# A change to a kernel

A Trainium2 kernel in raw Bass. Each change is traced through the code before it is run; then its result is given, and at the end why.

## The inputs

From the reference program:

~~~python
D_MODEL = 1024
BATCH = 1
SEQ = 512
DEPTH = 1
D_HEAD = 64
NSA_HEADS = 8
NSA_KV_HEADS = 2
NSA_GROUP = NSA_HEADS // NSA_KV_HEADS
D_NSA = NSA_HEADS * D_HEAD
D_KV = NSA_KV_HEADS * D_HEAD
N_BRANCH = 3
N_GATES = NSA_HEADS * N_BRANCH
CMP_BLOCK = 32
CMP_STRIDE = 16
CMP_HIDDEN = 256
SEL_BLOCK = 64
SEL_TOPK = 16
WINDOW = 512
Q_BLOCK = 64
GMLP_GROUPS = 8
GMLP_GROUP_DIM = 64
D_GMLP = GMLP_GROUPS * GMLP_GROUP_DIM
CHUNK = 128
D_MIX = D_NSA + D_GMLP
D_PROJ = D_NSA + 6 * D_KV + N_GATES + 2 * D_GMLP
SPLITS = (D_NSA, D_NSA + D_KV, D_NSA + 2 * D_KV, D_NSA + 3 * D_KV, D_NSA + 4 * D_KV, D_NSA + 5 * D_KV, D_NSA + 6 * D_KV, D_NSA + 6 * D_KV + N_GATES)
REL_BUCKETS = 32
REL_MAX_DIST = 128
D_FF = 2816
CONV_WIDTH = 3
EPS = 1e-6
NEG_INF = -1e30
FORCED_SCORE = 1e4
_first_inputs = first_inputs
_narrow_inputs = first_inputs
CHUNK_2 = 64
QBLOCK = 128
PLE_DIM = 256
N_BRANCH_2 = 4
GDN_HEADS = 4
GDN_HEAD_DIM = 128
GDN_WIDTH = GDN_HEADS * GDN_HEAD_DIM
GDN_CONV = 4
def setup_inputs(seed=0):
    out = dict(first_inputs(seed))
    for name, value in second_inputs(seed + 1).items():
        if name != "x":
            out[name + "_2"] = value
    for name, value in third_inputs(seed + 2).items():
        if name != "x":
            out[name + "_3"] = value
    return out
def setup_inputs(seed=0):
    import zlib
    import numpy as np
    out = dict(_drawn_inputs(seed))
    spreads = {}
    factors = {'q_norm': 3.35,
     'k_norm_cmp': 6.739,
     'k_norm_slc': 4.752,
     'k_norm_win': 4.772,
     'cmp_b1_k': 8.0,
     'dt_bias_2': 3.95,
     'ctx_3': 8.0,
     'c_ctx_3': 6.907,
     'b_ada_3': 8.0,
     'attn_norm_w_3': 8.0,
     'q_norm_w_3': 8.0,
     'kv_norm_w_3': 8.0,
     'w_uq_3': 8.0,
     'w_ukv_3': 8.0,
     'lambda_q1_3': 8.0,
     'lambda_k1_3': 8.0,
     'lambda_q2_3': 8.0,
     'lambda_k2_3': 8.0,
     'subln_w_3': 29.269,
     'w_out_3': 2.673,
     'ffn_norm_w_3': 8.0,
     'router_w_3': 3.185,
     'router_b_3': 56.843,
     'w1_3': 3.167,
     'b1_3': 50.243,
     'w2_3': 3.01,
     'b2_3': 200.0}
    for name, (base, spread) in spreads.items():
        noise = np.random.default_rng([zlib.crc32(name.encode()), seed]).standard_normal(out[name].shape)
        drawn = base * np.exp(spread * noise) if base else spread * noise
        out[name] = jnp.asarray(drawn.astype(out[name].dtype))
    for name, factor in factors.items():
        out[name] = (out[name] * factor).astype(out[name].dtype)
    return out
~~~

## The kernel

This version passes the check below. Parts that the changes do not touch are left out, as marked.

~~~python
import math
from contextlib import ExitStack, contextmanager
import numpy as np
import concourse.bass as bass
from concourse import mybir
F32 = mybir.dt.float32
F32R = mybir.dt.float32r
I32 = mybir.dt.int32
U32 = mybir.dt.uint32
ALU = mybir.AluOpType
ACT = mybir.ActivationFunctionType
AX_X = mybir.AxisListType.X
P = 128
T = 512
TT = T // P
D = 1024
KD = D // P
BANK = 512
# ... lines 19 to 21 left out
NSA_HEADS, NSA_GROUPS, DH = 8, 2, 64
CMP_BLOCK, CMP_STRIDE, CMP_HIDDEN = 32, 16, 256
NCMP = (T - CMP_BLOCK) // CMP_STRIDE + 1
CMP_PAIRS = CMP_BLOCK * DH // P
REL_BUCKETS, REL_MAX_DIST = 32, 128
STRIP = T + 3 * P
# ... lines 28 to 37 left out
TA = T + CTX
DIFF_HEADS, MLA_HEADS = 4, 4
LAM_INIT = 0.8 - 0.6 * math.exp(0.0)
# ... lines 41 to 44 left out
    def __init__(self, nc, ctx, dram):
        self.nc, self.ctx, self.dram = nc, ctx, dram
        self.psum = ctx.enter_context(nc.psum_tensor("psum", [P, 8 * BANK], F32))
        self.byte_of = {}
    @contextmanager
    def tensor(self, name, shape, dtype=F32):
        with self.nc.sbuf_tensor(name, shape, dtype) as t:
            self.byte_of[t.name] = self.nc.sbuf_base - 4 * math.prod(shape[1:])
            yield t
    def keep(self, name, shape, dtype=F32):
        return self.ctx.enter_context(self.tensor(name, shape, dtype))
    def over(self, name, ap, shape):
        at = self.byte_of[ap.tensor.name] + 4 * ap.offset
        return self.nc.alloc_sbuf_tensor_at(name, shape, F32R, offset=at)
    def bank(self, n, width=BANK):
        return self.psum[:, n * BANK:n * BANK + width]
    def c(self, name):
        at, n = CONST_AT[name]
        return self.const[:, at:at + n]
    def p(self, name, n=None):
        at, width = PARAM_AT[name]
# ... lines 66 to 70 left out
            def sb(what, shape, dtype=F32):
                return ctx.enter_context(self.tensor(f"{name}_{what}", shape, dtype))
            def sem(what):
                sems.append(nc.alloc_semaphore(f"{name}_{what}"))
                return sems[-1]
# ... lines 76 to 79 left out
    def __init__(self, eng, sem):
        self.eng, self.sem, self.n = eng, sem, 0
    def then(self, instruction):
        self.n = self.n + 1
        instruction.then_inc(self.sem, 1)
    def settle(self):
        self.eng.wait_ge(self.sem, self.n)
    def do(self, instruction):
        self.then(instruction)
        self.settle()
def wait_apart(eng, sem, count, passed):
    eng.wait_ge(sem, count)
    eng.sem_inc(passed, 1)
def at(ap, n):
    if isinstance(n, int):
        return ap[:, n, :]
    return ap[:, bass.ds(n, 1), :].rearrange("p a n -> p (a n)")
# ... lines 97 to 121 left out
    pairs, grid = DH // 4, 64
# ... lines 123 to 145 left out
    half = REL_BUCKETS // 2
# ... lines 147 to 150 left out
    rows = np.zeros((P, SKEW), np.float32)
    rows[bucket, np.arange(SKEW)] = dist >= 0
    rows[REL_BUCKETS] = dist < 0
    return rows
def places(named):
    found, n = {}, 0
    for name, a in named.items():
        found[name] = (n, a.shape[1])
        n += a.shape[1]
    return found, n
CONST_AT, CONST_N = places(constants())
# ... lines 162 to 170 left out
PARAM_AT, PARAM_N = {}, 0
# ... lines 172 to 174 left out
def feature_norm(k, name, groups, matrix, scale, eps, shift=None, memory=()):
    nc = k.nc
    results = [o for _, out, _ in groups for o in out]
# ... lines 178 to 183 left out
        squared, summed, rooted, turned, scaled, shifted, stored = (
            sem(x) for x in ("squared", "summed", "rooted", "turned", "scaled", "shifted", "results_stored"))
# ... lines 186 to 188 left out
                def _(sp):
                    for n, place in enumerate(memory):
                        sp.wait_ge(scaled, n + 1)
                        sp.dma_start(place, results[n]).then_inc(stored, 16)
                    sp.wait_ge(stored, 16 * len(memory))
# ... lines 194 to 234 left out
    rows = G * parts
# ... lines 236 to 241 left out
        squared, summed, rooted, cleared, picked, turned, spread, scaled = (sem(x) for x in (
            "squared", "summed", "rooted", "rows_cleared", "columns_picked", "turned", "spread", "scaled"))
        with nc.Block() as block:
            @block.gpsimd
            def _(pool):
                pool.memset(rstd[:, :], 0.0).then_inc(cleared, 1)
                pool.tensor_copy(column[:, :].rearrange("p (n m) -> p n m", n=rows),
                                 k.c("ident")[:, 0:rows].unsqueeze(2).broadcast_to([P, rows, P // parts])).then_inc(picked, 1)
# ... lines 250 to 289 left out
    def __init__(self, leading, rest):
        self.leading, self.rest = leading, rest
class Section:
    def __init__(self, weights, units, kc, source, finish, engine, chunks=4, width=T, by_tokens=False, rows=P, spent=False, split=True):
        self.weights, self.units, self.kc, self.source = weights, units, kc, source
        self.finish, self.engine, self.chunks = finish, engine, chunks
        self.width, self.by_tokens, self.rows, self.spent = width, by_tokens, rows, spent
# ... lines 297 to 306 left out
        lo, hi = self.cuts[c]
# ... lines 308 to 311 left out
    pairs = (units - 1) // 2
# ... lines 313 to 317 left out
        pairs = 0
# ... lines 319 to 329 left out
        landed0.append([list(x) for x in lands])
# ... lines 331 to 344 left out
        apart = {}
# ... lines 346 to 418 left out
            def take(eng, q, s, u, slot, turn):
                for j in range(s.chunks):
                    eng.wait_ge(ready[slot], turn * s.chunks + done0[q][slot] + j + 1)
                    s.finish(eng, u * s.chunks + j, k.bank(4 * slot + j, s.width)[0:s.rows, :]).then_inc(emptied[slot], 1)
# ... lines 423 to 474 left out
def activates_to(dst, func, bias=None):
# ... lines 476 to 478 left out
        return eng.activation(at(dst, n), ps, func, bias=col(bias, n))
    return finish
def head_copies(dst, src):
    return [(dst[h * DH:(h + 1) * DH, h, :], src[h * DH:(h + 1) * DH, :]) for h in range(2)]
class Unit:
    def __init__(self, products, keys, bias, gate, tiles, out, group, opens, closes):
        self.products, self.keys, self.bias, self.gate = products, keys, bias, gate
        self.tiles, self.out, self.group, self.opens, self.closes = tiles, out, group, opens, closes
def attention(k, name, rounds, copies, units, results, padded=(), gating=False, joined=False):
    nc = k.nc
    sequence = [u for slot in range(2) for u in units(slot)]
    N = len(sequence)
    U = N // 2
    wide = max(u.keys for u in sequence) > BANK
    score_buffers, turn_buffers = (2, 1) if wide else (4, 2)
    keys_max = max(u.keys for u in sequence)
    G = max(u.group for u in sequence) + 1
    n_copies = len(copies(0, 0))
    LAG = 2 if wide else 3
    AHEAD = LAG + 1
    def group(n):
        return (n // U) * G + sequence[n].group
# ... lines 501 to 505 left out
    with k.stage(name) as (sb, sem):
        masked_sb = sb("masked", [P, AHEAD, keys_max])
        probs = sb("probs", [P, AHEAD, keys_max])
        top, total, inverse = (sb(x, [P, AHEAD]) for x in ("top", "total", "inverse"))
        diag = sb("diag", [P, AHEAD, P])
        turned_sb = sb("turned", [P, 2, -(-keys_max // P) * P])
        scored, masked, exped, inverted, weighed, turned, copied, taken, passed, cleared = (sem(x) for x in (
            "scores_ready", "scores_masked", "probs_ready", "sums_inverted", "weights_ready",
            "probs_turned", "probs_copied", "results_taken", "waits_passed", "padding_cleared"))
        staged, summed = ([sem(f"{x}{slot}") for slot in range(2)] for x in ("operands_staged", "values_summed"))
        def scores_bank(n, keys):
            at = n % score_buffers * (4 // score_buffers) * BANK
            return k.psum[:, at:at + keys]
# ... lines 519 to 521 left out
        def out_bank(g):
            return k.psum[:, (6 + g % 2) * BANK:(6 + g % 2) * BANK + P]
# ... lines 524 to 529 left out
        with nc.Block() as block:
            @block.gpsimd
            def _(pool):
                for place in padded:
                    pool.memset(place, 0.0).then_inc(cleared, 1)
# ... lines 535 to 608 left out
                            dve.tensor_scalar(diag[:, b, :], k.c("ident"), inverse[:, b:b + 1], u.gate,
                                              ALU.mult, ALU.mult).then_inc(weighed, 1)
# ... lines 611 to 621 left out
            def _(act):
                def body(i):
                    for step in range(N + LAG):
                        if step < N:
                            u, b = sequence[step], step % AHEAD
                            if step >= AHEAD:
                                act.wait_ge(turned, i * N + step - AHEAD + 1)
                            act.wait_ge(masked, i * N + step + 1)
                            act.activation(probs[:, b, 0:u.keys], masked_sb[:, b, 0:u.keys], ACT.Exp, scale=-1.0,
                                           bias=top[:, b:b + 1], accum_out=total[:, b:b + 1]).then_inc(exped, 1)
                        v = step - LAG
                        if v in copied_units:
                            u, c = sequence[v], copy_of(v)
                            b = c % 2
                            if c >= 2:
                                act.wait_ge(summed[(c - 2) // (C // 2)], i * (C // 2) + (c - 2) % (C // 2) + 1)
                            act.wait_ge(turned, i * N + v + 1)
                            rows = max(keys for _, keys, _ in u.tiles)
# ... lines 640 to 645 stand in the diff
        landed = sem("inputs_landed")
        with nc.Block() as block:
            @block.sync
            def _(sp):
                sp.dma_start(k.x[:, :, :], k.dram["xT"].rearrange("(k p) t -> p k t", p=P)).then_inc(landed, 16)
                sp.dma_start(k.param[:, :], k.dram["params"]).then_inc(landed, 16)
                sp.wait_ge(landed, 48)
            @block.scalar
            def _(act):
                act.dma_start(k.const[:, :], k.dram["consts"]).then_inc(landed, 16)
def bias_strips(k, strips):
    nc = k.nc
    rows = P
    skewed = nc.dram_tensor("bias_skewed", (NSA_HEADS, P * (SKEW + 1)), F32, kind="Internal").ap()
    with k.stage("strips") as (sb, sem):
        bias = sb("rel_bias", [rows, NSA_HEADS])
# ... lines 662 to 664 left out
        landed, filled, spreaded, ready, copied, back = (sem(x) for x in (
# ... lines 666 to 718 left out
            def _(sp):
                for dst, src in pairs:
                    sp.dma_start(dst, src).then_inc(moved, 16)
                sp.wait_ge(moved, 16 * len(pairs))
def compress(k, raw_kc, raw_vc, k_cmp, v_cmp):
    nc = k.nc
    N = NSA_GROUPS * NCMP
    with k.stage("compress") as (sb, sem):
        pairs = [sb(f"pairs_{x}", [P, NSA_GROUPS, T]) for x in "kv"]
# ... lines 728 to 733 left out
        cleared, placed, hidden, kept, turned, gelued, outs, copied, last_landed = (sem(x) for x in (
            "ends_cleared", "blocks_ready", "hidden_ready", "hidden_kept", "hidden_turned", "hidden_gelued", "outputs_ready",
            "outputs_copied", "second_weights_landed"))
        raw_landed, landed = ([sem(f"{x}_{y}_landed") for y in "kv"] for x in ("pairs", "weights"))
        raws = (raw_kc, raw_vc)
        with nc.Block() as block:
# ... lines 740 to 752 left out
            def _(pool):
                for n in range(2):
                    pool.memset(pairs[n][:, :, T - 1:T], 0.0).then_inc(cleared, 1)
# ... lines 756 to 781 left out
            def _(dve):
                for n in range(2):
                    dve.wait_ge(raw_landed[n], 16 * 2 * NSA_GROUPS)
                    for j in range(CMP_PAIRS):
                        dve.tensor_scalar(blocks[n][:, j, :].rearrange("p (g n) -> p g n", g=NSA_GROUPS),
                                          pairs[n][:, :, 2 * j:2 * j + CMP_STRIDE * (NCMP - 1) + 1:CMP_STRIDE],
                                          k.p(f"cmp_pe_{'kv'[n]}")[:, j:j + 1], None, ALU.add).then_inc(placed, 1)
# ... lines 789 to 791 left out
                dve.wait_ge(outs, 1)
                dve.tensor_copy(k_cmp[:, :, :].rearrange("p g n -> p (g n)"), k.bank(0, N)).then_inc(copied, 1)
                for g in range(NSA_GROUPS):
                    dve.wait_ge(outs, 2 + g)
                    dve.tensor_copy(v_cmp[0:NCMP, g, :], k.psum[0:NCMP, (1 + g) * BANK:(1 + g) * BANK + DH]
                                    ).then_inc(copied, 1)
            @block.scalar
            def _(act):
                for n in range(2):
                    for c in range(2):
                        b = 2 * n + c
                        act.wait_ge(turned, b + 1)
# ... lines 804 to 841 stand in the diff
    with k.stage("sgu") as (sb, sem):
        w = sb("w", [P, G, P])
        gain = sb("gain", [P, T])
        b = sb("b", [P, G // 2, P])
# ... lines 846 to 850 left out
        landed, masked, squared, rooted, turned, scaled, mixed, biased, gated = (sem(x) for x in (
            "inputs_landed", "w_masked", "v_squared", "v_rooted", "rstd_ready", "v_scaled", "z_ready", "z_biased",
            "results_ready"))
        with nc.Block() as block:
            @block.sync
            def _(sp):
                sp.dma_start(w[:, :, :], k.dram["sgu_wT"].rearrange("j (g i) -> j g i", g=G)).then_inc(landed, 16)
                sp.dma_start(gain[:, :], k.dram["sgu_norm"][0:1, :].broadcast_to([P, T])).then_inc(landed, 16)
# ... lines 859 to 903 left out
    units = FF_CHUNKS
# ... lines 905 to 911 left out
        gate = sb("gate", [P, 2, T])
        hidden = sb("hidden", [P, 2, T])
        landed, masked, split, ready, based, tapped, silued, timed, kept, done = ([sem(f"{x}{i}") for i in range(2)] for x in (
            "weights_landed", "weights_masked", "weights_split", "sums_ready", "last_tap", "taps_added", "gate_ready",
            "hidden_ready", "hidden_masked", "unit_done"))
# ... lines 917 to 1054 left out
        summed, centered = sem("summed"), sem("centered")
        with k.nc.Block() as block:
            @block.tensor
            def _(pe):
                for m, s in enumerate(srcs):
                    last = pe.matmul(k.bank(0), k.c("ones"), s, start=(m == 0), stop=(m == n - 1))
                last.then_inc(summed, 1)
            @block.vector
            def _(dve):
                dve.wait_ge(summed, 1)
                for s in srcs:
                    dve.scalar_tensor_tensor(s, k.bank(0), -1.0 / (n * P), s, ALU.mult, ALU.add).then_inc(centered, 1)
# ... lines 1067 to 1076 left out
        gate = sb("gate", [P, 2, T])
        part = sb("part", [P, 2, T])
        landed, masked, split, ready, opened, timed, added = ([sem(f"{x}{i}") for i in range(2)] for x in (
            "weights_landed", "weights_masked", "weights_split", "sums_ready", "gate_ready", "gated", "added"))
# ... lines 1081 to 1161 left out
def rates(k, raw, g, beta, log_f):
    nc = k.nc
    H, F = GDN_HEADS, 8
    W = H + F
    with k.stage("rates") as (sb, sem):
        bias = sb("bias", [P, 2 * H + F])
        y, mag, e, s, s2, p = (sb(x, [P, TT, W]) for x in ("y", "mag", "e", "s", "s2", "p"))
        rate = sb("rate", [P, H])
        landed, biased, exped, own, other = (sem(x) for x in (
            "biases_landed", "y_ready", "exp_ready", "vector_steps", "scalar_steps"))
        with nc.Block() as block:
            @block.sync
            def _(sp):
                sp.dma_start(bias[:, :], k.dram["rate_biases"][0:1, :].broadcast_to([P, 2 * H + F])).then_inc(landed, 16)
# ... lines 1176 to 1211 left out
        summed, copied, moved, filled = (sem(x) for x in ("sums_ready", "rows_copied", "rows_moved", "ones_filled"))
        with nc.Block() as block:
            @block.tensor
            def _(pe):
                for n in range(TT):
                    last = pe.matmul(k.psum[0:H, n * P:T], log_f[:, n, :], k.c("upto")[:, 0:T - n * P],
                                     start=(n == 0), stop=(n == TT - 1))
                last.then_inc(summed, 1)
            @block.vector
            def _(dve):
                dve.wait_ge(summed, 1)
                dve.tensor_copy(row[:, 0, :], k.psum[0:H, 0:T]).then_inc(copied, 1)
                dve.tensor_scalar(row[:, 1, :], k.psum[0:H, 0:T], -1.0, None, ALU.mult).then_inc(copied, 1)
            @block.gpsimd
            def _(pool):
                pool.memset(f_query[:, :, :], 1.0).then_inc(filled, 1)
                pool.memset(f_key[:, :, :], 1.0).then_inc(filled, 1)
# ... lines 1229 to 1237 left out
    nc, pairs = k.nc, 4
    M = 4
    first = [0, BANK, 2 * BANK, BANK + 3 * P]
# ... lines 1241 to 1244 left out
        qs, ks, vs = sb("q", [P, 2, 2, T]), sb("k", [P, 2, T]), sb("v", [P, 2, TT, P])
        mag, soft, att = (sb(x, [P, 2, COLS]) for x in ("mag", "softplus", "att"))
        scored, absed, exped, logged, added, soft_ready, summed, weighed, valued, cleared = (sem(x) for x in (
            "scores_ready", "magnitudes", "exps", "logs", "softplus_added", "softplus_ready", "sums_ready",
            "weights_ready", "values_summed", "padding_cleared"))
        staged, taken = ([sem(f"{x}{slot}") for slot in range(2)] for x in ("operands_staged", "results_taken"))
# ... lines 1251 to 1260 left out
            def _(pool):
                pool.memset(qs[:, :, :, :], 0.0).then_inc(cleared, 1)
# ... lines 1263 to 1343 left out
                    def take(slot):
                        dve.wait_ge(valued, i * M + 2 * slot + 2)
                        dst = at(out, 2 * i + slot)
                        dve.tensor_tensor(dst, k.bank(6 + slot), dst, ALU.mult).then_inc(taken[slot], 1)
# ... lines 1348 to 1362 left out
        def sb(what, shape):
            return ctx.enter_context(k.tensor(f"fox_{what}", shape, F32))
# ... lines 1365 to 1388 left out
def delta_rule(k, qkv, g, beta, out):
# ... lines 1390 to 1419 left out
            def mask(name):
                return k.c(name)[:, 0:P].unsqueeze(1).broadcast_to([P, H, P])
# ... lines 1422 to 1585 left out
    with k.stage("delta_scan") as (sb, sem):
# ... lines 1587 to 1591 left out
        N = T // C
        with nc.Block() as block:
            @block.gpsimd
            def _(pool):
                pool.memset(state[:, 0, :, :], 0.0).then_inc(cleared, 1)
# ... lines 1597 to 1687 left out
            def _(dve):
                for out, a, b in triples:
                    dve.tensor_tensor(out, a, b, ALU.mult).then_inc(done, 1)
# ... lines 1691 to 1693 left out
        def sb(what, shape, stack=ctx):
            return stack.enter_context(k.tensor(f"second_{what}", shape, F32))
# ... lines 1696 to 1728 left out
            def _(sp):
                sp.dma_start(per_layer[:, :, :], k.dram["pT"].rearrange("(c p) t -> p c t", p=P)).then_inc(landed, 16)
                sp.wait_ge(landed, 16)
# ... lines 1732 to 1741 left out
        def sb(what, shape):
            return ctx.enter_context(k.tensor(f"second_{what}", shape, F32))
# ... lines 1744 to 1765 left out
                def _(dve):
                    for n in range(4):
                        dve.tensor_tensor(wide[:, n, pad:pad + T], wide[:, n, pad:pad + T], lin[:, n, :],
                                          ALU.mult).then_inc(opened_, 1)
                @block.gpsimd
                def _(pool):
                    pool.memset(wide[:, :, 0:pad], 0.0).then_inc(cleared, 1)
# ... lines 1773 to 1802 left out
def lay_out_second(i, a, p):
# ... lines 1804 to 1812 left out
    gates = units_of(w[:, 7696:], 1)
# ... lines 1814 to 1822 left out
def modulation(k, mod):
    nc = k.nc
    with ExitStack() as ctx:
# ... lines 1826 to 1832 left out
        with k.stage("ada_turn") as (sb, sem):
            turned, biased = sem("turned"), sem("biased")
            with nc.Block() as block:
                @block.tensor
                def _(pe):
                    for n in range(6 * KD):
                        last = pe.transpose(k.psum[:, 2 * n:2 * n + 2], rows[:, n * P:(n + 1) * P], k.c("ident")[0:2, 0:2])
                    last.then_inc(turned, 1)
                @block.vector
                def _(dve):
# ... lines 1843 to 1849 stand in the diff
        own, summed, exped = sem("vector_steps"), sem("sums_ready"), sem("exps_ready")
        lam = k.p("lambdas")
        with nc.Block() as block:
            @block.vector
            def _(dve):
                step = Steps(dve, own)
                step.then(dve.tensor_tensor(prod[:, 0:1], lam[:, 0:1], lam[:, 1:2], ALU.mult))
                step.then(dve.tensor_tensor(prod[:, 1:2], lam[:, 2:3], lam[:, 3:4], ALU.mult))
                for n, (part, stream, weight) in enumerate(((1, 0, "attn_norm_w"), (1, 1, "attn_norm_w"), (4, 0, "ffn_norm_w"))):
                    step.then(dve.scalar_tensor_tensor(gains[:, n, :], mod[:, part * KD:(part + 1) * KD, stream], 1.0,
                                                       k.p(weight), ALU.add, ALU.mult))
# ... lines 1861 to 1867 stand in the diff
                pe.matmul(k.bank(0, 2), k.c("ones"), prod[:, :], start=True, stop=True).then_inc(summed, 1)
            @block.scalar
            def _(act):
                act.wait_ge(summed, 1)
                act.activation(exps[:, :], k.bank(0, 2), ACT.Exp).then_inc(exped, 1)
def rotate(k, name, pairs):
    nc = k.nc
    with k.stage(name) as (sb, sem):
        turn, keep = sb("turned", [P, 2, T]), sb("kept", [P, 2, T])
        swapped, own, done = sem("swapped"), sem("vector_steps"), sem("rotated")
        with nc.Block() as block:
            @block.tensor
            def _(pe):
                for n, (_, x) in enumerate(pairs):
                    if n >= 2:
                        pe.wait_ge(own, 2 * (n - 1))
                    pe.matmul(k.bank(n % 2), k.c("rope_swap"), x, start=True, stop=True).then_inc(swapped, 1)
            @block.vector
            def _(dve):
                for n, (out, x) in enumerate(pairs):
                    dve.wait_ge(swapped, n + 1)
                    if n >= 2:
                        dve.wait_ge(done, n - 1)
                    dve.tensor_tensor(turn[:, n % 2, :], k.bank(n % 2), k.c("rope_sin"), ALU.mult).then_inc(own, 1)
# ... lines 1892 to 1898 stand in the diff
            return stack.enter_context(k.tensor(f"third_{what}", shape, F32))
        dq, dk, dv = sb("dq", [P, 4, T]), sb("dk", [P, 4, TA]), sb("dv", [P, TA // P, 4 * P])
        cq, ckv, kr = sb("cq", [P, 2, T]), sb("ckv", [P, 1, TA]), sb("kr", [P, 1, TA])
        zeros = sb("zeros", [P, TA])
        with ExitStack() as inputs:
            hc = sb("ctx_normed", [P, KD, CTX], inputs)
            with ExitStack() as raw:
                cx = sb("ctx", [P, KD, CTX], raw)
                with k.stage("ctx_in") as (sb2, sem):
# ... lines 1908 to 1910 left out
                        def _(sp):
                            sp.dma_start(cx[:, :, :], d["ctxT"].rearrange("(k p) t -> p k t", p=P)).then_inc(landed, 16)
                            sp.wait_ge(landed, 16)
                        @block.gpsimd
                        def _(pool):
                            pool.memset(zeros[:, :], 0.0).then_inc(cleared, 1)
# ... lines 1917 to 1938 left out
            ], room={"parts": [mix]})
        rotate(k, "rope_diff", [(dq[:, n, :], dq[:, n, :]) for n in range(4)]
               + [(dk[:, n, CTX:TA], dk[:, n, CTX:TA]) for n in range(4)] + [(kr[:, 0, CTX:TA], kr[:, 0, CTX:TA])])
        halves = [(0, BANK), (BANK, TA)]
        feature_norm(k, "latent_norm", [([cq[:, n, :] for n in range(2)], [cq[:, n, :] for n in range(2)],
# ... lines 1944 to 1962 stand in the diff
        kn, mv = dk, dv
        def queries(eng, n, ps):
            return eng.activation(qn[:, n, :] if n < 4 else qr[:, n - 4, :], ps, ACT.Copy, scale=scale)
        def shifted(finish, first):
            return lambda eng, n, ps: finish(eng, n + first, ps)
        project(k, "proj3b", [
# ... lines 1969 to 1972 left out
            Section(d["w3_uk"], 1, 1, ckv[:, :, CTX:TA], lambda eng, n, ps: eng.activation(kn[:, n, CTX:TA], ps, ACT.Copy),
                    "scalar"),
            Section(d["w3_uv"], 1, 1, ckv, lambda eng, n, ps: eng.activation(mv[:, n, :], ps, ACT.Copy), "scalar",
                    chunks=3, by_tokens=True),
            Section(d["w3_uv"], 1, 1, ckv[:, :, 3 * P:TA], lambda eng, n, ps: eng.activation(mv[:, 3 + n, :], ps, ACT.Copy),
# ... lines 1978 to 1999 stand in the diff
    tokens_of = table[P:(B + 1) * P, :].rearrange("(b p) one -> b (p one)", p=P)
    with k.stage("route") as (sb, sem):
        top, ids = sb("top", [P, TT, 8]), sb("ids", [P, TT, 8], U32)
        idf, neg = sb("ids_f", [P, TT, 8]), sb("neg", [P, TT])
        ex, total, inv = sb("exps", [P, TT, K]), sb("total", [P, TT]), sb("inverse", [P, TT])
# ... lines 2005 to 2010 left out
        own, exped, ranked, started, ended, mapped, filled, scattered, loaded, cast, turned = (sem(x) for x in (
# ... lines 2012 to 2064 left out
            def _(act):
                act.wait_ge(own, 12)
                for t in range(TT):
                    act.activation(ex[:, t, :], top[:, t, 0:K], ACT.Exp, bias=neg[:, t:t + 1],
                                   accum_out=total[:, t:t + 1]).then_inc(exped, 1)
# ... lines 2070 to 2104 left out
            def _(sp):
                sp.wait_ge(own, 12)
                sp.dma_start(tokens_of, fill[:, :]).then_inc(filled, 16)
                sp.wait_ge(scattered, 16 * TT * K)
                sp.dma_start(row_i[:, :], tokens_of).then_inc(loaded, 16)
def experts(k, rows, row_of, block_expert, bias_parts, results):
    nc, d = k.nc, k.dram
    UNITS, HALVES, LOADS, LEADING = 4, 12, 6, 4
    HALF, WIDE = 2 * P, KD // 2 * BANK
    INVERSE = 1.0 / SWIGLU_ALPHA
    SILU_LIMIT = SWIGLU_ALPHA * LIMIT / (1.0 + math.exp(-SWIGLU_ALPHA * LIMIT))
    with k.stage("experts") as (sb, sem):
# ... lines 2117 to 2158 left out
        with nc.Block() as block:
# ... lines 2160 to 2273 left out
                    def mask(h):
                        act.wait_ge(landed[h], b * 16 + 16)
                        act.wait_ge(consumed, b * HALVES + h + HALVES - LEADING + 1)
                        act.copy(leading[h % LEADING], place(ring, h)).then_inc(masked, 1)
# ... lines 2278 to 2317 left out
            def _(dve):
# ... lines 2319 to 2368 left out
                for u in range(UNITS):
                    dve.tensor_tensor(pick[0:2 * UNITS, u, :], k.c("ident")[0:2 * UNITS, 2 * u:2 * u + 1].broadcast_to([2 * UNITS, P]),
                                      k.c("ident")[0:2 * UNITS, 2 * u + 1:2 * u + 2].broadcast_to([2 * UNITS, P]),
                                      ALU.add).then_inc(picked, 1)
                split_x(0, 0)
                blocks(dve, body)
def third_block(k):
    nc, d = k.nc, k.dram
    with ExitStack() as ctx:
# ... lines 2378 to 2389 stand in the diff
                        mod[:, bass.ds(n + first, 1), 0:1].rearrange("p a b -> p (a b)")
                    return eng.scalar_tensor_tensor(at(k.x, n), ps, g, at(k.x, n), ALU.mult, ALU.add)
                return finish
            project(k, "out3", [Section(d["w_out_3"], 2, KD, mix, gated_residual(2 * KD), "vector", spent=True)])
# ... lines 2394 to 2396 left out
        gate = sb("gate", [P, TT, TOP_K])
        dest = sb("dest", [P, TT, TOP_K], I32)
        by_expert = sb("gate_by_expert", [EXPERTS, T])
        rows = nc.dram_tensor("token_rows", (T + 1, D), F32, kind="Internal").ap()
        results = nc.dram_tensor("expert_rows", ((SLOTS_MAX + 2) * P, D), F32, kind="Internal").ap()
        residual = nc.dram_tensor("residual_kept", (P, KD * T), F32, kind="Internal").ap()
        bias_parts = nc.dram_tensor("bias_parts", (EXPERTS, 2 * 4, BANK), F32, kind="Internal").ap()
        with ExitStack() as routing:
            row_of = sb("row_of", [P, SLOTS_MAX + 2], I32, routing)
            block_expert = sb("block_expert", [1, SLOTS_MAX + 3], I32, routing)
            with ExitStack() as deciding:
                logits, bias = sb("logits", [P, TT, EXPERTS], F32, deciding), sb("router_b", [P, EXPERTS], F32, deciding)
# ... lines 2409 to 2418 left out
def token_rows(k, rows, bias, bias_parts, residual):
    nc = k.nc
    with k.stage("token_rows") as (sb, sem):
        by_token, zero = sb("by_token", [P, TT, D]), sb("zero", [1, D])
        b1, b1_leading, b1_rest = sb("b1", [P, BANK]), sb("b1_leading", [P, BANK], F32R), sb("b1_rest", [P, BANK], F32R)
        turned, copied, cleared, stored, b1_landed, b1_raised, b1_masked, b1_split = (sem(x) for x in (
# ... lines 2425 to 2464 left out
def combine(k, results, gate, dest, by_expert, mod, residual):
    nc = k.nc
    with k.stage("combine") as (sb, sem):
# ... lines 2468 to 2472 left out
        N = TT * TOP_K
        with nc.Block() as block:
            @block.sync
            def _(sp):
                sp.dma_start(b2[:, :], k.dram["b2_3"]).then_inc(landed, 16)
                sp.dma_start(k.x[:, :, :].rearrange("p k t -> p (k t)"), residual).then_inc(back, 16)
# ... lines 2479 to 2594 left out
def kernel(**inputs):
# ... lines 2596 to 2599 left out
    dram = {n: nc.dram_tensor(f"in_{n}", v.shape, F32, kind="ExternalInput").ap() for n, v in arrays.items()}
    dram["out"] = nc.dram_tensor("out", (D, T), F32, kind="ExternalOutput").ap()
# ... lines 2602 to 2604 left out
~~~

## The check

Each version is built for the chip and then run in the instruction-level simulator with its race detector on. The run must end, and the outputs must be finite and agree with the reference within bounds. A version can fail by a data race, a semaphore race, a deadlock, NaN or inf, wrong values, a read of memory that it has not written, or a refusal by the build. The simulator fills memory that was never written with NaN and refuses most reads of bytes that still belong to an earlier tile.

## Change 1, to the kernel above

~~~diff
--- before.py
+++ after.py
@@ -640,6 +640,172 @@
                             act.copy(turned_sb[0:rows, b, 0:len(u.tiles) * P],
                                      turned_bank(v)[0:rows, 0:len(u.tiles) * P]).then_inc(copied, 1)
                 loop(act, body)
+class Pair:
+    def __init__(self, products, keys, biases, gate, tiles, outs, group, opens, closes):
+        self.products, self.keys, self.biases, self.gate = products, keys, biases, gate
+        self.tiles, self.outs, self.group, self.opens, self.closes = tiles, outs, group, opens, closes
+def paired_attention(k, name, pairs, results, joined=False, apart=False):
+    nc = k.nc
+    NP = len(pairs)
+    wide = max(u.keys for u in pairs) > BANK
+    LAG, HELD = (1, 1) if wide else (2, 2)
+    DEEP = LAG + 1
+    keys_max = max(u.keys for u in pairs)
+    moves = [(p, hs) for p in range(NP) for hs in (((0,), (1,)) if apart else ((0, 1),))]
+    per = len(moves) // NP
+    groups = []
+    for p, hs in moves:
+        g = pairs[p].group[hs[0]]
+        if g not in groups:
+            groups.append(g)
+    def group(e):
+        p, hs = moves[e]
+        return groups.index(pairs[p].group[hs[0]])
+    with k.stage(name) as (sb, sem):
+        masked_sb = sb("masked", [P, DEEP, 2, keys_max])
+        probs = sb("probs", [P, DEEP, 2, keys_max])
+        top, total, inverse = (sb(x, [P, DEEP, 2]) for x in ("top", "total", "inverse"))
+        diag = sb("diag", [P, DEEP, 2, P])
+        turned_sb = sb("turned", [P, 2, 2 * BANK])
+        scored, masked, exped, inverted, gated, weighed, turned, copied, summed, taken, passed = (sem(x) for x in (
+            "scores_ready", "scores_masked", "probs_ready", "sums_inverted", "inverses_gated", "weights_ready", "probs_turned",
+            "probs_copied", "values_summed", "results_taken", "waits_passed"))
+        def scores_bank(p, h, keys):
+            first = (2 * h if wide else 2 * (p % HELD) + h) * BANK
+            return k.psum[:, first:first + keys]
+        def turned_at(h):
+            return (4 + (h if not (apart or joined) else 0)) * BANK
+        def out_bank(g):
+            return k.psum[:, (6 + g % 2) * BANK:(6 + g % 2) * BANK + P]
+        with nc.Block() as block:
+            @block.tensor
+            def _(pe):
+                def scores(p):
+                    u = pairs[p]
+                    if p >= HELD:
+                        pe.wait_ge(masked, 2 * (p - HELD + 1))
+                    last = {}
+                    for m, (lefts, rights) in enumerate(u.products):
+                        for lo in range(0, u.keys, BANK):
+                            hi = min(lo + BANK, u.keys)
+                            for h in range(2):
+                                last[h] = pe.matmul(scores_bank(p, h, u.keys)[:, lo:hi], lefts[h], rights[h][:, lo:hi],
+                                                    start=(m == 0), stop=(m == len(u.products) - 1))
+                    for h in range(2):
+                        last[h].then_inc(scored, 1)
+                def turn(e):
+                    p, hs = moves[e]
+                    u, b = pairs[p], p % DEEP
+                    pe.wait_ge(weighed, p + 1)
+                    if e:
+                        pe.wait_ge(copied, e)
+                    for h in hs:
+                        for n, (lo, keys, _) in enumerate(u.tiles):
+                            last = pe.matmul(k.psum[0:keys, turned_at(h) + n * P:turned_at(h) + (n + 1) * P],
+                                             probs[:, b, h, lo:lo + keys], diag[:, b, h, :],
+                                             start=(not joined or (h == 0 and n % (BANK // P) == 0)),
+                                             stop=(not joined or h == 1), skip_group_check=joined)
+                    last.then_inc(turned, 1)
+                def values(e):
+                    p, hs = moves[e]
+                    u, g = pairs[p], group(e)
+                    pe.wait_ge(copied, e + 1)
+                    if u.opens and g >= 2:
+                        pe.wait_ge(taken, g - 1)
+                    for n, (_, keys, of) in enumerate(u.tiles):
+                        for h in hs if not joined else (0,):
+                            at_h = 0 if apart or joined else h * BANK
+                            last = pe.matmul(out_bank(g)[u.outs[h][0]:u.outs[h][1], :], of[h],
+                                             turned_sb[0:keys, e % 2, at_h + n * P:at_h + (n + 1) * P],
+                                             start=(u.opens and n == 0), stop=(u.closes and n == len(u.tiles) - 1))
+                    last.then_inc(summed, 1)
+                for step in range(NP + LAG + 1):
+                    if step < NP:
+                        scores(step)
+                    v, w = step - LAG, step - LAG - 1
+                    if apart:
+                        if 0 <= v < NP:
+                            turn(2 * v)
+                        if 0 <= w:
+                            values(2 * w + 1)
+                        if 0 <= v < NP:
+                            turn(2 * v + 1)
+                            values(2 * v)
+                    else:
+                        if 0 <= v < NP:
+                            turn(v)
+                        if 0 <= w:
+                            values(w)
+            @block.vector
+            def _(dve):
+                def mask(p):
+                    u, b = pairs[p], p % DEEP
+                    for h in range(2):
+                        if p >= DEEP:
+                            dve.wait_ge(exped, 2 * (p - DEEP) + h + 1)
+                        wait_apart(dve, scored, 2 * p + h + 1, passed)
+                        dve.tensor_tensor_reduce(masked_sb[:, b, h, 0:u.keys], scores_bank(p, h, u.keys), u.biases[h],
+                                                 -1.0, 3.0e38, ALU.add, ALU.min, top[:, b, h:h + 1]).then_inc(masked, 1)
+                def weigh(p):
+                    u, b = pairs[p], p % DEEP
+                    dve.wait_ge(exped, 2 * p + 2)
+                    dve.reciprocal(inverse[:, b, :], total[:, b, :]).then_inc(inverted, 1)
+                    dve.wait_ge(inverted, p + 1)
+                    if u.gate is not None:
+                        dve.tensor_tensor(inverse[:, b, :], inverse[:, b, :], u.gate, ALU.mult).then_inc(gated, 1)
+                        dve.wait_ge(gated, p + 1)
+                    if p >= DEEP:
+                        dve.wait_ge(turned, per * (p - DEEP + 1))
+                    dve.tensor_tensor(diag[:, b, :, :], k.c("ident").unsqueeze(1).broadcast_to([P, 2, P]),
+                                      inverse[:, b, :].unsqueeze(2).broadcast_to([P, 2, P]), ALU.mult).then_inc(weighed, 1)
+                def take(e):
+                    p, hs = moves[e]
+                    if not pairs[p].closes:
+                        return
+                    dve.wait_ge(summed, e + 1)
+                    dve.tensor_copy(results(pairs[p].group[hs[0]]), out_bank(group(e))).then_inc(taken, 1)
+                for step in range(NP + LAG + 2):
+                    if step < NP:
+                        mask(step)
+                    v = step if wide else step - 1
+                    if 0 <= v < NP:
+                        weigh(v)
+                    x = step - LAG - 2
+                    if 0 <= x < NP:
+                        for e in range(per * x, per * x + per):
+                            take(e)
+            @block.scalar
+            def _(act):
+                def exp(p, h):
+                    u, b = pairs[p], p % DEEP
+                    if p >= DEEP:
+                        act.wait_ge(turned, per * (p - DEEP + 1))
+                    act.wait_ge(masked, 2 * p + h + 1)
+                    act.activation(probs[:, b, h, 0:u.keys], masked_sb[:, b, h, 0:u.keys], ACT.Exp, scale=-1.0,
+                                   bias=top[:, b, h:h + 1], accum_out=total[:, b, h:h + 1]).then_inc(exped, 1)
+                def copy(e):
+                    p, _ = moves[e]
+                    u = pairs[p]
+                    if e >= 2:
+                        act.wait_ge(summed, e - 1)
+                    act.wait_ge(turned, e + 1)
+                    rows, n = max(keys for _, keys, _ in u.tiles), len(u.tiles) * P
+                    if apart or joined:
+                        act.copy(turned_sb[0:rows, e % 2, 0:n], k.psum[0:rows, 4 * BANK:4 * BANK + n]).then_inc(copied, 1)
+                    else:
+                        act.copy(turned_sb[0:rows, e % 2, :].rearrange("p (h n) -> p h n", h=2)[:, :, 0:n],
+                                 k.psum[0:rows, 4 * BANK:6 * BANK].rearrange("p (h n) -> p h n", h=2)[:, :, 0:n]
+                                 ).then_inc(copied, 1)
+                for step in range(NP + LAG):
+                    v = step - LAG
+                    if step < NP:
+                        exp(step, 0)
+                    if v >= 0:
+                        copy(per * v)
+                    if step < NP:
+                        exp(step, 1)
+                    if v >= 0 and apart:
+                        copy(2 * v + 1)
 def load_inputs(k):
     nc = k.nc
     with k.stage("inputs") as (sb, sem):
@@ -804,38 +970,26 @@
                         act.activation(hid[n][:, c, :], k.bank(2 + b, N), ACT.Gelu_apprx_tanh,
                                        bias=k.p(f"cmp_b1_{'kv'[n]}", c)).then_inc(gelued, 1)
 def sparse_attention(k, q, k_cmp, v_cmp, k_slc, k_win, v_both, gates, strips, out):
-    for g in range(NSA_GROUPS):
-        with ExitStack() as ctx:
-            def sb(what, shape):
-                return ctx.enter_context(k.tensor(f"nsa{g}_{what}", shape, F32))
-            qs = sb("q", [P, 2, 2, T])
-            strip = sb("strip", [P, 2, 2, STRIP])
-            def copies(i, slot, g=g):
-                pair, h = 2 * g + slot, 4 * g + 2 * slot
-                return [*head_copies(qs[:, slot, :, :], at(q, pair)), (strip[:, slot, :, :], strips[:, h:h + 2, :])]
-            def units(slot, g=g):
-                found = []
-                for t in range(TT):
-                    keys = (t + 1) * P
-                    lo = 3 * P - t * P
-                    for h in range(2):
-                        query = qs[:, slot, h, t * P:(t + 1) * P]
-                        gate = gates[:, t, 4 * g + 2 * slot + h, :]
-                        first = lo + CMP_BLOCK - 1
-                        found.append(Unit([(query, k_cmp[:, g, :])], NCMP,
-                                          strip[:, slot, h, first:first + CMP_STRIDE * (NCMP - 1) + 1:CMP_STRIDE],
-                                          gate[:, 0:1], [(0, NCMP, v_cmp[0:NCMP, g, :])],
-                                          (h * DH, (h + 1) * DH), t, True, False))
-                        for b, keys_of in ((1, k_slc), (2, k_win)):
-                            found.append(Unit([(query, keys_of[:, g, 0:keys])], keys, strip[:, slot, h, lo:lo + keys],
-                                              gate[:, b:b + 1],
-                                              [(n * P, P, v_both[:, n, (b - 1) * P + g * DH:(b - 1) * P + (g + 1) * DH])
-                                               for n in range(t + 1)],
-                                              (h * DH, (h + 1) * DH), t, False, b == 2))
-                return found
-            def results(i, t, g=g):
-                return at(out, 2 * g + i)[:, t * P:(t + 1) * P]
-            attention(k, f"nsa{g}", 2, copies, units, results, padded=[qs[:, :, :, :]])
+    pairs = []
+    for n in range(NSA_HEADS // 2):
+        g, head = n // 2, 2 * n
+        halves = [slice(h * DH, (h + 1) * DH) for h in range(2)]
+        for t in range(TT):
+            keys = (t + 1) * P
+            lo = 3 * P - t * P
+            queries = [q[half, n, t * P:(t + 1) * P] for half in halves]
+            outs = [(h * DH, (h + 1) * DH) for h in range(2)]
+            first = lo + CMP_BLOCK - 1
+            places = [(n, t)] * 2
+            pairs.append(Pair([(queries, [k_cmp[half, g, :] for half in halves])], NCMP,
+                              [strips[:, head + h, first:first + CMP_STRIDE * (NCMP - 1) + 1:CMP_STRIDE] for h in range(2)],
+                              gates[:, t, head:head + 2, 0], [(0, NCMP, [v_cmp[0:NCMP, g, :]] * 2)], outs, places, True, False))
+            for b, keys_of in ((1, k_slc), (2, k_win)):
+                pairs.append(Pair([(queries, [keys_of[half, g, 0:keys] for half in halves])], keys,
+                                  [strips[:, head + h, lo:lo + keys] for h in range(2)], gates[:, t, head:head + 2, b],
+                                  [(m * P, P, [v_both[:, m, (b - 1) * P + g * DH:(b - 1) * P + (g + 1) * DH]] * 2)
+                                   for m in range(t + 1)], outs, places, False, b == 2))
+    paired_attention(k, "nsa", pairs, lambda at_: out[:, at_[0], at_[1] * P:(at_[1] + 1) * P])
 def spatial_gate(k, u, v, out):
     nc = k.nc
     G, chunks = 8, T // P
@@ -1843,7 +1997,7 @@
                     dve.wait_ge(turned, 1)
                     dve.tensor_tensor(mod[:, :, :], k.psum[:, 0:12 * KD].rearrange("p (n c) -> p n c", c=2),
                                       k.p("b_ada").unsqueeze(2).broadcast_to([P, 6 * KD, 2]), ALU.add).then_inc(biased, 1)
-def third_columns(k, mod, gains, subln, minus_lam):
+def third_columns(k, mod, gains, subln, signs):
     nc = k.nc
     with k.stage("third_columns") as (sb, sem):
         prod, exps, diff = sb("products", [P, 2]), sb("exps", [P, 2]), sb("difference", [P, 1])
@@ -1861,7 +2015,8 @@
                 step.then(dve.tensor_scalar(subln[:, :], k.p("subln_w"), 1.0 - LAM_INIT, None, ALU.mult))
                 dve.wait_ge(exped, 1)
                 step.do(dve.tensor_tensor(diff[:, :], exps[:, 1:2], exps[:, 0:1], ALU.subtract))
-                step.do(dve.tensor_scalar(minus_lam[:, :], diff[:, :], -LAM_INIT, None, ALU.add))
+                step.do(dve.tensor_scalar(signs[:, 1:2], diff[:, :], -LAM_INIT, None, ALU.add))
+                step.then(dve.memset(signs[:, 0:1], 1.0))
             @block.tensor
             def _(pe):
                 pe.wait_ge(own, 2)
@@ -1892,7 +2047,7 @@
                     dve.tensor_tensor(keep[:, n % 2, :], x, k.c("rope_cos"), ALU.mult).then_inc(own, 1)
                     dve.wait_ge(own, 2 * n + 2)
                     dve.tensor_tensor(out, turn[:, n % 2, :], keep[:, n % 2, :], ALU.add).then_inc(done, 1)
-def mixers(k, mod, gains, subln, minus_lam, mix):
+def mixers(k, mod, gains, subln, signs, mix):
     nc, d = k.nc, k.dram
     with ExitStack() as ctx:
         def sb(what, shape, stack=ctx):
@@ -1944,19 +2099,12 @@
                                          [k.p("q_norm_w", n) for n in range(2)])], k.c("ones"), 1.0 / 256, "eps")
         feature_norm(k, "latent_kv_norm", [([ckv[:, 0, a:b]], [ckv[:, 0, a:b]], [k.p("kv_norm_w")]) for a, b in halves],
                      k.c("ones"), 1.0 / P, "eps")
-        with ExitStack() as heads:
-            qs, ks, vs = sb("diff_q", [P, 2, 2, T], heads), sb("diff_k", [P, 2, TA], heads), sb("diff_v", [P, 2, TA // P, P], heads)
-            def copies(i, slot):
-                head = 2 * i + slot
-                cols = slice(head * P, (head + 1) * P) if isinstance(i, int) else bass.ds(head * P, P)
-                return [*head_copies(qs[:, slot, :, :], at(dq, head)), (ks[:, slot, :], at(dk, head)),
-                        (vs[:, slot, :, :], dv[:, :, cols])]
-            def units(slot):
-                return [Unit([(qs[:, slot, m, t * P:(t + 1) * P], ks[:, slot, :])], TA, zeros[:, :],
-                             minus_lam[:, :] if m else 1.0, [(n * P, P, vs[:, slot, n, :]) for n in range(TA // P)],
-                             (0, P), t, m == 0, m == 1) for t in range(TT) for m in range(2)]
-            attention(k, "diff", DIFF_HEADS, copies, units, lambda i, t: at(mix, i)[:, t * P:(t + 1) * P],
-                      padded=[qs[:, :, :, :]], joined=True)
+        halves = [slice(h * DH, (h + 1) * DH) for h in range(2)]
+        pairs = [Pair([([dq[half, head, t * P:(t + 1) * P] for half in halves], [dk[half, head, :] for half in halves])], TA,
+                      [zeros[:, :]] * 2, signs[:, :],
+                      [(n * P, P, [dv[:, n, head * P:(head + 1) * P]]) for n in range(TA // P)], [(0, P)], [(head, t)] * 2,
+                      True, True) for head in range(DIFF_HEADS) for t in range(TT)]
+        paired_attention(k, "diff", pairs, lambda at_: mix[:, at_[0], at_[1] * P:(at_[1] + 1) * P], joined=True)
         chunk_norms(k, "diff_norm", [(mix[:, n, :], mix[:, n, :], subln[:, :]) for n in range(DIFF_HEADS)], 1, 1.0 / P, "eps")
         scale = (P + DH) ** -0.5
         qn, qr = sb("mla_qn", [P, 4, T]), sb("mla_qr", [P, 2, T])
@@ -1978,22 +2126,17 @@
                     "scalar", chunks=3, by_tokens=True),
         ])
         rotate(k, "rope_mla", [(qr[:, n, :], qr[:, n, :]) for n in range(2)])
-        with ExitStack() as heads:
-            qrs = sb("mla_qrs", [P, 2, 2, T], heads)
-            def copies(i, slot):
-                return head_copies(qrs[:, slot, :, :], qr[:, slot, :])
-            def units(slot):
-                found = []
-                for t in range(TT):
-                    here = slice(t * P, (t + 1) * P)
-                    for h in range(2):
-                        head = 2 * slot + h
-                        found.append(Unit([(qn[:, head, here], kn[:, head, :]), (qrs[:, slot, h, here], kr[:, 0, :])], TA,
-                                          zeros[:, :], 1.0, [(n * P, P, mv[:, n, head * P:(head + 1) * P]) for n in range(TA // P)],
-                                          (0, P), 2 * t + h, True, True))
-                return found
-            attention(k, "mla", 2, copies, units,
-                      lambda i, g: at(mix, 4 + 2 * i + g % 2)[:, (g // 2) * P:(g // 2 + 1) * P], padded=[qrs[:, :, :, :]])
+        pairs = []
+        for slot in range(MLA_HEADS // 2):
+            heads = (2 * slot, 2 * slot + 1)
+            for t in range(TT):
+                here = slice(t * P, (t + 1) * P)
+                pairs.append(Pair([([qn[:, head, here] for head in heads], [kn[:, head, :] for head in heads]),
+                                   ([qr[half, slot, here] for half in halves], [kr[half, 0, :] for half in halves])], TA,
+                                  [zeros[:, :]] * 2, None,
+                                  [(n * P, P, [mv[:, n, head * P:(head + 1) * P] for head in heads]) for n in range(TA // P)],
+                                  [(0, P)] * 2, [(head, t) for head in heads], True, True))
+        paired_attention(k, "mla", pairs, lambda at_: mix[:, 4 + at_[0], at_[1] * P:(at_[1] + 1) * P], apart=True)
 def route(k, logits, gate, dest, row_of, block_expert, gate_by_expert):
     nc, E, K, B = k.nc, EXPERTS, TOP_K, SLOTS_MAX + 1
     table = nc.dram_tensor("row_tokens", ((B + 1) * P, 1), I32, kind="Internal").ap()
@@ -2378,12 +2521,12 @@
         def sb(what, shape, dtype=F32, stack=ctx):
             return stack.enter_context(k.tensor(f"third_{what}", shape, dtype))
         mod, gains = sb("mod", [P, 6 * KD, 2]), sb("gains", [P, 3, KD])
-        subln, minus_lam = sb("subln", [P, 1]), sb("minus_lam", [P, 1])
+        subln, signs = sb("subln", [P, 1]), sb("signs", [P, 2])
         modulation(k, mod)
-        third_columns(k, mod, gains, subln, minus_lam)
+        third_columns(k, mod, gains, subln, signs)
         with ExitStack() as attend:
             mix = sb("mix", [P, KD, T], F32, attend)
-            mixers(k, mod, gains, subln, minus_lam, mix)
+            mixers(k, mod, gains, subln, signs, mix)
             def gated_residual(first):
                 def finish(eng, n, ps):
                     g = mod[:, first + n, 0:1] if isinstance(n, int) else \
~~~

### Trace

1. The hunks, in diff order.
 - New `Pair` and `paired_attention`: SBUF `masked`, `probs`, `top`, `total`, `inverse`, `diag`, `turned`; score banks 0-3, turned banks 4-5, out banks 6-7; eleven semaphores.
 - `sparse_attention`: staging copies `qs` and `strip` go; 16 (n,t) places times 3 pairs = 48 pairs, keys at most 512.
 - `third_columns`: `minus_lam` [P,1] becomes `signs` [P,2], with a memset of column 0.
 - `mixers`, diff part: 16 pairs, `joined=True`, keys TA.
 - `mixers`, mla part: 2 slots times 4 t = 8 pairs, `apart=True`, gate None, keys TA.
 - `third_block`: allocates and passes `signs`.

2. Operands on half partitions. The old query was placed in partitions h*64..h*64+63 and multiplied by all 128 rows of `k_cmp`, `k_slc`, `k_win`, `dk` and `kr`, with zeros elsewhere. So the live key rows for half h were already h*64..h*64+63, exactly what `k_cmp[half, g, :]` and `kr[half, 0, :]` take now. Both operands start at 0 or 64, a legal row tile. Do two row tiles meet in one bank? The Trainium skill's PSUM page says different row tiles must not write one bank at once. Half 0 goes to bank 2*(p%2) or banks 0-1, half 1 to the odd bank or banks 2-3. They stay apart.

3. Out banks in nsa. Half 0 writes partitions 0-63 and half 1 64-127 of one bank, both with `start=(u.opens and n == 0)`. Does the second start clear the first half's bits? The same page gives the zero region as bank times written quadrants, so quadrants 2-3 only. The sums over cmp, slc and win survive.

4. Joined turning. With TA above 512, `zeros` is [P,TA] and `halves` split at BANK; CTX is on a left-out line, but 3 token chunks plus the rest from 3*P point to TA = 768. Start is set for h=0 at n=0 (bank 4) and n=4 (bank 5); n=1..3 and 5 find clear bits and overwrite; h=1 adds. `inverse` is multiplied by `signs` = (1, minus lambda) and spread on `diag`. This equals the old two-unit accumulation. `signs[:, 0:1]` is written by the memset before the stage's block ends, hence before diff reads it.

5. nsa schedule, LAG 2, HELD 2, DEEP 3. Engine step s on TensorE: scores(s), turn(s-2), values(s-3). scores(s) needs masked 2(s-1), which mask(s-2) gave. turn(s-2) needs weigh(s-2), done on VectorE step s-1, and copied s-2. ScalarE step s: exp(s,0) needs turned s-2, i.e. turn(s-3) from TensorE step s-1; copy(s-2) needs turn(s-2) and values(s-4). At s=3 values(0) needs copied 1: fine. A group opening at e=3g waits `taken` >= g-1, whose last take is e=3g-4; values(3g) runs at TensorE step 3g+3 and that take at VectorE step 3g-4+4 = 3g. No cycle. The last values is e=47 at step 50, and take(47) comes at VectorE step 51, the last of range(52).

6. Buffer reuse in nsa. `masked_sb[b,h]` and `top` wait for exped of p-3; `probs` and `total` wait for turned p-2, which implies weighed p-2; `diag` waits turned p-2; `turned_sb[e%2]` waits summed e-1. `inverse` is rewritten after exped 2p+2, and exp(p) came after turned p-2, hence after weighed p-2. Each reuse is ordered.

7. diff schedule, LAG 1, HELD 1, DEEP 2, per 1. TensorE step s: scores(s), turn(s-1), values(s-2). Group g equals p, so values(s-2) waits `taken` >= s-3, meaning take(s-4). VectorE runs take(x) at step x+3, so take(s-4) falls in step s-1, which needs scores(s-1) first. Does weigh(s) ahead of take hold it? It needs exped 2s+2; exp(s,1) follows copy(s-1) on ScalarE, which needs turn(s-1) on TensorE step s. turn(s-1) needs weigh(s-1). All earlier than the blocked point. No cycle.

8. mla schedule, same constants but per 2. Moves are (p,(0,)),(p,(1,)); groups are (head,t), all distinct, so `group(e)` = e, and `u.opens` is True for each. TensorE step s with v=s-1: scores(s), turn(2s-2), values(2s-3), turn(2s-1), values(2s-2).
 - s=0: scores(0).
 - s=1: scores(1), turn(0), turn(1), values(0). w=-1 gives nothing more. values(0) has g=0: no wait on `taken`.
 - s=2: scores(2), turn(2), values(1) with g=1, turn(3), values(2) with g=2.
 `if u.opens and g >= 2: pe.wait_ge(taken, g - 1)` gives wait `taken` >= 1, the evacuation of bank 6 for group 0.

9. Who raises `taken` to 1? Only `take(0)`. VectorE has `x = step - LAG - 2` = step-3, so take(0) belongs to VectorE step 3. Steps 0-2 hold mask and weigh only.
 Step 3 opens with `mask(3)`, since 3 < NP = 8. Its h=0 pass does `wait_apart(dve, scored, 2 * p + h + 1, passed)`, scored >= 7.
 TensorE raises `scored` by 2 per scores call; after scores(0..2) it stands at 6. The seventh increment comes from scores(3), in TensorE step 3, after values(2).

10. Could VectorE pass mask(3) some other way? No other line increments `scored`, and one in-order stream runs mask before weigh and take. Could TensorE pass values(2)? `taken` stays 0, and scores(3) is behind it in the instruction stream. So TensorE waits on `taken` >= 1 and VectorE on `scored` >= 7, for ever. ScalarE completes exp(2) and copy(2), copy(3), then stops in step 3 at masked >= 7. The cycle does not depend on timing.

11. Remaining places. The mla `inverted` wait with gate None counts p+1 correctly. Stage space for mla at TA=768: 12288+12288+2048+8192 bytes plus small columns, against about 26 KiB before plus 8 KiB of `qrs` removed: small growth. nsa and diff drop their staging tensors. `tensor_tensor_reduce` has one PSUM and one SBUF input, legal. ScalarE's copy reads PSUM and writes SBUF, legal.

12. Weighing. nsa and diff close on order, space and values. The mla call has a wait cycle in its third TensorE step, certain on every schedule, with no earlier fault found. The forecast is a deadlock.

Verdict before the run: it deadlocks (chance of passing: 3 in 100).

### Result

The version deadlocked.

~~~text
DeadlockException: Deadlock detected!
simulate(): machine quiescent with 42 timeline(s) still parked — deadlock:
  core 0 I-14357: parked on SemWait { wait: SyncWait { sync_type: semaphore, id: 109, ant_name: Some("mla_results_taken"), wait_mode: sem_ge_imm, wait_value: Some(1), wait_reg: None }, receive_overhead_ns: 29 }
  core 0 I-14645: parked on SemWait { wait: SyncWait { sync_type: semaphore, id: 100, ant_name: Some("mla_scores_ready"), wait_mode: sem_ge_imm, wait_value: Some(7), wait_reg: None }, receive_overhead_ns: 11 }
[cut]
~~~

## Trying a fix

Steps 8 to 10 found it: TensorE's `values(2)` is parked on `mla_results_taken` >= 1 and VectorE's `mask(3)` on `mla_scores_ready` >= 7. With `apart`, `take(0)` must precede `mask(3)`, so the cure belongs in VectorE's take offset, one step earlier.

~~~diff
--- before.py
+++ after.py
@@ -771,5 +771,5 @@
                     if 0 <= v < NP:
                         weigh(v)
-                    x = step - LAG - 2
+                    x = step - LAG - (1 if apart else 2)
                     if 0 <= x < NP:
                         for e in range(per * x, per * x + per):
~~~

At VectorE step s the mla call now takes moves 2s-4 and 2s-3. `values(2s-3)` needs only `take(2s-5)`, done one step earlier, and `values(2s-2)` needs `take(2s-4)`, now ahead of `mask(s+1)`. `weigh(s)` rests on `turn(2s-2)`, before both values calls. The last take falls at step 9 of `range(11)`. nsa and diff keep their offset. The remaining risk is a later fault in mla that the deadlock hid. Chance of passing: 88 in 100.

The patched version passed the check.

The run confirms that the patch cures the cycle; no chip run was made. Both takes of a pair move ahead of the next `mask`, though the cycle required that only of the first; the other take waits on nothing later than `values(2s-3)`. No part of the change is given up, and no other call needs mending. "needs only `take(2s-5)`" holds among takes: `values(2s-3)` also waits on `copied`.

## Why change 1 failed

A count that guards a bank must be raised before its engine meets a wait for work issued behind the guarded instruction. With `apart=True`, each move opens its own group, so the guard advances twice per step, while a take offset that suits one move per step lags. The old mla call used `attention`, one unit per step; what protected it is likely its left-out take schedule.

A chip would be expected to hang too (not run): the counts follow from the code, and the Trainium skill's page on debugging hangs lists unsatisfiable semaphore waits as a cause.

The trace in hindsight. The forecast was right, and steps 8 to 10 decided it. One index in step 7 is wrong: "Does weigh(s) ahead of take hold it?" concerns `take(s-4)` in VectorE step s-1, where `weigh(s-1)` stands ahead, needing `exped` 2s. The closure survives, since `turn(s-2)` on TensorE step s-1 still precedes `values(s-2)`. Steps 4 and 11 took TA = 768 from the printed sections because the line for CTX is left out. The patched version leaves the take offset of `nsa` and `diff` as it was, and its pass supports the closures for both.

To carry over. When one software-pipelined routine serves modes with one or two moves per step, unroll each mode and check that each bank-release count is raised before the releasing engine meets a wait for work issued behind the blocked instruction.
